# A change to a kernel

A Trainium2 kernel in raw Bass. Each change is traced through the code before it is run; then its result is given, and at the end why.

## The inputs

From the reference program:

~~~python
D_MODEL = 1024
BATCH = 1
SEQ = 256
DEPTH = 1
CHUNK = 64
N_MEM = 256
EPS = 1e-6
SB_HEADS = 8
SB_HEAD_DIM = 64
SB_WIDTH = SB_HEADS * SB_HEAD_DIM
SB_Q_BLOCK = 128
GDN_HEADS = 4
GDN_HEAD_DIM = 128
GDN_WIDTH = GDN_HEADS * GDN_HEAD_DIM
CONV_WIDTH = 4
X_HEADS = 4
X_HEAD_DIM = D_MODEL // X_HEADS
PEER_HEADS = 8
PEER_KEYS = 128
PEER_EXPERTS = PEER_KEYS * PEER_KEYS
PEER_TOPK = 16
PEER_QDIM = 256
PEER_TOKEN_BLOCK = 128
IN_SPLIT_SIZES = (SB_WIDTH, SB_WIDTH, SB_WIDTH, GDN_WIDTH, GDN_WIDTH, GDN_WIDTH, GDN_WIDTH,
                  GDN_HEADS, GDN_HEADS, D_MODEL, D_MODEL)
IN_COLS = 3 * SB_WIDTH + 4 * GDN_WIDTH + 2 * GDN_HEADS + 2 * D_MODEL
GLA_HEADS = 4
GLA_DK = 128
GLA_DV = 128
GLA_LOWRANK = 16
GLA_TAU = 16.0
GLA_QK = GLA_HEADS * GLA_DK
GLA_V = GLA_HEADS * GLA_DV
SGU_GROUPS = 4
SGU_GROUP_DIM = 128
SGU_BLOCK = 128
SGU_W = SGU_GROUPS * SGU_GROUP_DIM
PEER_DKEY = 256
PEER_NKEYS = 128
PEER_EXPERTS_2 = PEER_NKEYS * PEER_NKEYS
def setup_inputs(seed=0):
    out = dict(first_inputs(seed))
    for name, value in second_inputs(seed + 1).items():
        if name != "x":
            out[name + "_2"] = value
    return out
def setup_inputs(seed=0):
    import zlib
    import numpy as np
    out = dict(_drawn_inputs(seed))
    spreads = {}
    factors = {'g_cross': 3.327,
     'g_mem': 2.79,
     'gla_norm_g_2': 67.424,
     'sgu_ln_g_2': 154.462,
     'sgu_ln_b_2': 156.218,
     'sgu_b_2': 74.261,
     'g_peer': 3.065,
     'norm2_g_2': 21.175}
    for name, (base, spread) in spreads.items():
        noise = np.random.default_rng([zlib.crc32(name.encode()), seed]).standard_normal(out[name].shape)
        drawn = base * np.exp(spread * noise) if base else spread * noise
        out[name] = __import__('jax').numpy.asarray(drawn.astype(out[name].dtype))
    for name, factor in factors.items():
        out[name] = (out[name] * factor).astype(out[name].dtype)
    return out
~~~

## The kernel

This version passes the check below. Parts that the changes do not touch are left out, as marked.

~~~python
import concourse.bass as bass
from concourse import mybir
from contextlib import ExitStack
F32 = mybir.dt.float32
F32R = mybir.dt.float32r
BF16 = mybir.dt.bfloat16
F16 = mybir.dt.float16
U32 = mybir.dt.uint32
I32 = mybir.dt.int32
ALU = mybir.AluOpType
AF = mybir.ActivationFunctionType
AX = mybir.AxisListType.X
P = 128
T = 256
D = 1024
KD = D // P
# ... lines 17 to 32 stand in the diff
        self.eng, self.sem, self.count, self.passed = eng, sem, 0, {}
    def wait(self, *tokens):
        for tok in tokens:
            if tok is None:
                continue
            if isinstance(tok, list):
                self.wait(*tok)
                continue
            if isinstance(tok, dict):
                self.wait(*tok.values())
                continue
            sem, value = tok
            if self.passed.get(sem.name, 0) < value:
                self.eng.wait_ge(sem, value)
                self.passed[sem.name] = value
    def done(self, ins):
        ins.then_inc(self.sem, 1)
        self.count += 1
        return (self.sem, self.count)
    def last(self):
        return (self.sem, self.count)
class Slot:
    def __init__(self, sem):
        self.sem, self.count, self.free = sem, 0, []
# ... lines 57 to 64 left out
def program(nc, ctx, I, out):
    def sem(name):
        return ctx.enter_context(nc.semaphore(name))
    PE = Engine(nc.tensor, sem("s_pe"))
    ACT = Engine(nc.scalar, sem("s_act"))
    DVE = Engine(nc.vector, sem("s_dve"))
    POOL = Engine(nc.gpsimd, sem("s_pool"))
    SP = Engine(nc.sync, sem("s_sp"))
    pe, act, dve, pool, sp = nc.tensor, nc.scalar, nc.vector, nc.gpsimd, nc.sync
    def everything():
        return [e.last() for e in (PE, ACT, DVE, POOL)]
# ... lines 76 to 84 left out
    def at(off, shape, dt):
        names[0] += 1
        return nc.alloc_sbuf_tensor_at(f"m{names[0]}", shape, dt, offset=off)
    def new(shape, dt):
        n = 4 if dt in (F32, F32R, U32, I32) else 2
        for s in shape[1:]:
            n *= s
        return at(take(n), shape, dt)
    K = 1024
    X = new([P, 2, D], F32)
    IDF = new([P, P], F32)
    ONES = new([P, P], F32)
    TU2 = new([P, P], F32)
    TS2 = new([P, P], F32)
    SBT = new([P, P], F32)
    NEGT = new([P, P], F32)
    UT_O = top[0]
    NEGS = new([P, P], F32)
    M1N = new([P, P], F32)
    MT = [new([P, P], F32) for _ in range(6)]
    assert top[0] - UT_O == 4 * K
    SEL = new([P, 2, P], F32)
# ... lines 107 to 114 stand in the diff
    COL = new([P, 8], F32)
    ST = new([P, 64], F32)
    SM_O = take(512)
    SMRAW = at(SM_O, [P, 8, 16], F32)
    SMHI = new([P, 8, 16], F32R)
    SMLO = new([P, 8, 16], F32R)
# ... lines 121 to 125 left out
    def q(kb, shape, dt=F32):
        n = 4 if dt in (F32, F32R, U32, I32) else 2
        for s in shape[1:]:
            n *= s
        assert kb * K + n <= Q_SIZE, (kb, shape, Q_SIZE)
        return at(Q_O + int(kb * K), shape, dt)
    RAW = [at(RAW_O + i * 8 * K, [P, 2048], F32) for i in range(3)]
    HI = [at(HL_O + 2 * i * 8 * K, [P, 2048], F32R) for i in range(2)]
    LO = [at(HL_O + (2 * i + 1) * 8 * K, [P, 2048], F32R) for i in range(2)]
    RAW.append(q(67, [P, 2048]))
    IOTI = q(113, [P, P], I32)
    NH = at(N_O, [P, KD, T], F32R)
    NL = at(N_O + 8 * K, [P, KD, T], F32R)
    BANK = [ctx.enter_context(nc.psum_tensor(f"bank{i}", [P, 512], F32)) for i in range(8)]
    bank_free = [[] for _ in range(8)]
# ... lines 141 to 156 left out
    t_x = [load_misc(X[:, b, :], I["x"][0, P * b:P * b + P, :]) for b in range(2)]
# ... lines 158 to 160 left out
    def load_vectors():
# ... lines 162 to 166 left out
        for i, name in enumerate(("g_peer", "norm2_g_2")):
            sp.dma_start(GPN[:, i, :], I[name].rearrange("o (p k) -> (o p) k", k=KD)).then_inc(s_vec, 16)
# ... lines 169 to 171 left out
    def pool_seq(ins):
        tok = POOL.done(ins)
        POOL.wait(tok)
        return tok
    def select(ap, base, cm, pattern, op, fill):
        return pool_seq(pool.affine_select(out=ap, in_=ap, compare_op=op, fill=fill, base=base,
                                           pattern=pattern, channel_multiplier=cm))
    for i, v in enumerate((EPS, 1.0, 0.0)):
        pool_seq(pool.memset(COL[:, i:i + 1], v))
    C_EPS, C_ONE, C_ZERO = COL[:, 0:1], COL[:, 1:2], COL[:, 2:3]
# ... lines 182 to 184 left out
    t_idf = select(IDF[:], 0, 1, [[-1, P]], ALU.not_equal, 1.0)
    t_ones = pool_seq(pool.memset(ONES[:], 1.0))
    t_col = t_ones
    def triangle(tile_, base, cm, step, op):
        pool_seq(pool.memset(tile_[:], 1.0))
# ... lines 190 to 192 left out
    pool_seq(pool.memset(TU2[0:64, 64:128], 0.0))
    pool_seq(pool.memset(TS2[64:128, 0:64], 0.0))
    pool_seq(pool.memset(NEGT[:], 0.0))
    select(NEGT[:], 0, -1, [[1, P]], ALU.is_ge, NEG)
    pool_seq(pool.memset(NEGT[0:64, 64:128], NEG))
    pool_seq(pool.memset(NEGS[:], 0.0))
    select(NEGS[:], 0, 1, [[-1, P]], ALU.is_gt, NEG)
    pool_seq(pool.memset(NEGS[64:128, 0:64], NEG))
    pool_seq(pool.memset(SEL[:], 0.0))
    pool_seq(pool.memset(SEL[0:64, 0, :], 1.0))
    t_const = pool_seq(pool.memset(SEL[64:128, 1, :], 1.0))
    def masks():
        triangle(SBT, 0, 1, -1, ALU.is_ge)
        pool_seq(pool.tensor_copy(IDB[:], IDF[:]))
        pool_seq(pool.memset(M1N[:], 0.0))
        select(M1N[:].rearrange("p (g two) -> p g two", two=2)[:, :, 0], -1, 1, [[-2, 64]], ALU.not_equal, 1.0)
        for lv in range(6):
            s = 1 << lv
            v = MT[lv][:].rearrange("p (g two s) -> p g two s", two=2, s=s)
            pool_seq(pool.memset(MT[lv][:], 0.0))
            pool_seq(pool.memset(v[:, :, 1, :], 1.0))
            select(v, 0, 1, [[-2 * s, P // (2 * s)], [0, 2], [0, s]], ALU.is_ge, 0.0)
            select(v, s - 1, -1, [[2 * s, P // (2 * s)], [0, 2], [0, s]], ALU.is_ge, 0.0)
        pool_seq(pool.memset(SBM[:], -1.0))
        select(SBM[:, 0:128], 0, -1, [[1, P]], ALU.is_gt, 0.0)
        select(SBM[:, 256:384], 0, -1, [[1, P]], ALU.is_gt, 0.0)
        pool_seq(pool.memset(NEGB[:], 0.0))
# ... lines 220 to 228 stand in the diff
        DVE.wait(t)
        bank_free[bank] = [DVE.done(dve.tensor_copy(VT[:, c0:c0 + n], BANK[bank][:, 0:n]))]
        return bank_free[bank][0]
    G_MIX, G_CROSS, G_MEM, G_N1 = (VT[:, 8 * i:8 * i + 8] for i in range(4))
    G_PEER, G_N2 = GPN[:, 0, :], GPN[:, 1, :]
    CONVW = VT[:, 32:80]
    G_GDN = VT[:, 80:81]
    G_GLA = VT[:, 81:85]
    def load_raw(parts, aside=False):
        i = 3 if aside else loads[0] % 3
        loads[0] += not aside
        SP.wait(raw[i].free)
        for c0, k, src in parts:
            n = 1
            for d in src.shape[1:]:
# ... lines 244 to 257 left out
    hl_free = {(j, h): [] for j in range(2) for h in range(2)}
# ... lines 259 to 263 left out
    def split_next():
# ... lines 265 to 275 left out
        ACT.wait(t_load, hl_free[j, h])
        t_hi = ACT.done(act.activation(hi, v, AF.Copy))
        E, e = (POOL, pool) if h in low_by_pool else (DVE, dve)
        E.wait(t_hi, t_load, hl_free[j, h])
# ... lines 280 to 298 left out
        hl_free[key] = [t]
# ... lines 300 to 310 left out
        hl_free[key] = [t]
# ... lines 312 to 357 left out
    def rstd_of(o, ss, t_ss, scale, tmp, bias=None):
# ... lines 359 to 363 left out
        return ACT.done(act.activation(o, tmp, AF.Exp, scale=-0.5, bias=bias))
# ... lines 365 to 381 left out
        return r, ACT.done(act.activation(r, tmp, AF.Exp, scale=-0.5))
# ... lines 383 to 386 left out
    def norm_T(src, t_src, gcol, xs, hi, lo, t_free, banks, toks):
        ss = parts(1)
        t_ss = [squares(src, [t_src[b], t_free], xs, b, 0, D, ss[:, b, :]) for b in range(2)]
        t_sc = [scaled(xs, src, b, t_src[b], (ss[:, b, :], t_ss[b], C_EPS, t_col)) for b in range(2)]
        yield 0.0, 2.0
        yield from transpose_split(xs, t_sc, gcol, hi, lo, t_free, banks, toks)
    def transpose_split(xs, t_sc, gcol, hi, lo, t_free, banks, toks, strided=False):
        t_tr = [None] * 4
        for b in range(2):
            for i in range(4):
                PE.wait(t_idf, bank_free[banks[i]], t_sc[b])
# ... lines 398 to 402 left out
        for k in range(KD):
            i, j = k % 4, k // 4
            v = BANK[banks[i]][:, j * T:j * T + T]
            ACT.wait(t_tr[i], t_free, t_vt, toks.get(k - 4))
# ... lines 407 to 435 left out
    def two(b):
        return BANK[b][:].rearrange("p (c t) -> p c t", c=2)
    def copy_to(dst, name=None, scale=1.0, *waits):
# ... lines 439 to 446 left out
    def sigmoid_to(dst, name, *waits):
        def finish(c, b, t):
            ACT.wait(t, *waits)
            t_e = ACT.done(act.activation(dst(c), two(b), AF.Exp, scale=-1.0))
            ACT.wait(t_e)
# ... lines 452 to 491 left out
    ALOG = q(104.8125, [P, 4])
# ... lines 493 to 514 left out
    def stream_ba():
# ... lines 516 to 518 left out
        t_l = DVE.done(dve.tensor_tensor(SMLO[:, :, 0:8], SMRAW[:, :, 0:8], SMHI[:, :, 0:8].bitcast(F32), ALU.subtract))
        yield 0.0
        PE.wait(t_h, t_l, t_n, bank_free[4])
# ... lines 522 to 524 left out
    def conv_in(c, b, t):
        ACT.wait(t, t_pad, t_vt)
        for i in range(2):
            t_y = ACT.done(act.activation(CT[:, 2 * c + i, :], BANK[b][:, T * i:T * i + T], AF.Identity,
                                          scale=CONVW[:, 36 + 2 * c + i:37 + 2 * c + i], bias=C_ZERO))
# ... lines 530 to 542 left out
        while name not in d:
# ... lines 544 to 554 left out
    KBG, KDEC, VB, QD, DA, DQ, AT, TM, TT, M1, BS = (q8(60.25 + 4 * i) for i in range(11))
# ... lines 556 to 565 left out
    BETA, EB, GX, GA, GL = small(0, 8), small(8, 8), small(16, 8), small(24, 8), small(32, 8)
    GG, NGC, BGE, GC = small(40, 8), small(48, 8), small(56, 8), small(64, 8)
    EX, NEGA = small(72, 32), small(104, 4)
# ... lines 569 to 573 left out
    def gdn_gates():
# ... lines 575 to 577 left out
        bank_free[4] = [t]
# ... lines 579 to 583 left out
        bank_free[5] = [t_bav]
# ... lines 585 to 589 left out
        t_e = ACT.done(act.activation(b4(EB), bav[:, :, 0:4], AF.Exp, scale=-1.0))
        t_a = ACT.done(act.activation(NEGA, ALOG[:], AF.Exp))
        DVE.wait(t_e)
# ... lines 593 to 602 left out
        t_l = ACT.done(act.activation(GL, GA, AF.Ln, bias=C_ONE))
        DVE.wait(t_l)
        t = DVE.done(dve.scalar_tensor_tensor(GL, GX, 0.0, GL, ALU.max, ALU.add))
        DVE.wait(t, t_a)
        t_g = DVE.done(dve.scalar_tensor_tensor(b4(GG), b4(GL), -1.0, NEGA.unsqueeze(1).to_broadcast([P, 2, 4]),
                                                ALU.mult, ALU.mult))
        yield 0.0, 3.0
        PE.wait(t_g, bank_free[5], t_const)
# ... lines 611 to 618 left out
        bank_free[5] = [t_gc]
# ... lines 620 to 652 left out
        gt.update(beta=t_beta, ex=t_ex, bge=t_bge, er=t_er, dec=t_dec)
    def gdn():
        t_c = {}
        for c in range(7):
            if c < 6:
# ... lines 658 to 660 left out
                for j in range(3):
                    for i in range(2):
                        blk = 2 * c + i
                        DVE.wait(t_c[c][i])
# ... lines 665 to 673 left out
            ACT.wait(t_c[c - 1])
# ... lines 675 to 736 left out
        for hb in range(2):
            for src, bnk in ((4, 6), (8, 7)):
# ... lines 739 to 742 left out
                t_tr = PE.done(ins)
                DVE.wait(t_tr, t_bge, t_ex, t_beta)
# ... lines 745 to 759 left out
        def below(lv, E, e):
            E.wait(t_AT, t_qd, t_masks, t_bs_free[lv % 2])
            t_bs[lv] = E.done(e.tensor_tensor(BSS[lv % 2][:], AT[:], MT[lv][:].unsqueeze(1).to_broadcast([P, 8, P]), ALU.mult))
        below(1, DVE, dve)
        POOL.wait(t_AT, t_A, t_qd)
        t = POOL.done(pool.tensor_tensor(TT[:], AT[:], MT[0][:].unsqueeze(1).to_broadcast([P, 8, P]), ALU.mult))
        POOL.wait(t)
# ... lines 767 to 884 left out
        bank_free[bank] = [t_r]
# ... lines 886 to 895 left out
    def stick():
# ... lines 897 to 901 left out
        for h in range(8):
# ... lines 903 to 916 left out
            t_l = ACT.done(act.activation(s1[:], s1[:], AF.Ln, bias=C_ONE))
            DVE.wait(t_l, t_sa[par])
# ... lines 919 to 931 left out
            t_a = ACT.done(act.activation(sa[:], z, AF.Exp))
            bank_free[2] = [t_a]
            yield 1.6, 0.6
            PE.wait(t_a, tok["sbv", pr // 2], bank_free[3] if par == 0 else None)
# ... lines 936 to 957 left out
    def merge(parts, t_parts, gates, mh, ml, t_free, tmp, toks):
# ... lines 959 to 975 left out
        t_g = {}
# ... lines 977 to 1042 left out
    t_ph = everything()
# ... lines 1044 to 1052 left out
    POOL.wait(t_ph)
# ... lines 1054 to 1057 left out
    def softmax():
        t_p = [None] * 8
        for h in range(4):
# ... lines 1061 to 1073 left out
            for tb in range(2):
                t = ACT.done(act.activation(PR[:, 2 * h + tb, :], BANK[b][:, tb * T:tb * T + T], AF.Exp, bias=nb[:, tb:tb + 1],
                                            scale=0.0625, accum_out=sm[:, tb:tb + 1]))
# ... lines 1077 to 1094 left out
    def weighted():
        for h in range(4):
# ... lines 1097 to 1104 left out
            t_hi = ACT.done(act.activation(NH[:, 2 * h:2 * h + 2, :], two(b), AF.Copy))
            DVE.wait(t_hi, t_nq)
            t_lo = DVE.done(dve.tensor_tensor(NL[:, 2 * h:2 * h + 2, :], two(b), NH[:, 2 * h:2 * h + 2, :].bitcast(F32), ALU.subtract))
# ... lines 1108 to 1118 left out
    t_gf1 = load_misc(GF1[:], I["g_final"].unsqueeze(0).to_broadcast([P, D]), t_ph)
# ... lines 1120 to 1124 left out
    split_small()
    run(residual(NH, NL, t_o, XS))
    t_X = tok["X"]
    def peer(gcol, XS, KEYT, t_key, shared, u_name, v_name, gelu, GF, load_gf, plan_next, stats_of, scale_by):
        t_ph = everything()
# ... lines 1130 to 1154 stand in the diff
        GH = q(64, [P, LAG, T])
        o = 64 + LAG
        def one_hots(kb):
            return (q(kb, [P, 2, P, 4], F16), q(kb + 2, [P, 2, 32, 4], F16),
                    q(kb + 2.5, [P, 2, 64, 4], F16))
# ... lines 1160 to 1164 left out
        ATB = q(o + 13, [P, T], F16)
        BTB = q(o + 13.5, [P, T], F16)
        GP = [q(o + 14 + 0.5 * i, [P, T], F16) for i in range(2)]
        UT = at(UT_O, [P, 1024], F32)
        t_n = {}
        run(transpose_split(XS, tok["sc"], gcol, NH, NL, t_ph, (4, 5, 6, 7), t_n, True))
        UH = [HI[0][:, 1024 * i:1024 * i + 1024].rearrange("p (k e) -> p k e", k=KD) for i in range(2)]
        UL = [LO[0][:, 1024 * i:1024 * i + 1024].rearrange("p (k e) -> p k e", k=KD) for i in range(2)]
        VH = [HI[1][:, 1024 * i:1024 * i + 1024] for i in range(2)]
        VL = [LO[1][:, 1024 * i:1024 * i + 1024] for i in range(2)]
# ... lines 1175 to 1181 stand in the diff
        AL += [q(8 * LAST + 2 * i + 1, [P, T], F32R) for i in range(LAST)]
        v_free = {}
        a_free = {}
        def buffer(n):
            return n % 2 if n < 128 - LAST else 2 + n - (128 - LAST)
        ut_free = [t_ph]
# ... lines 1188 to 1190 left out
        def table(name, n):
            t_l, i = load_raw([(0, 2, I[name][0, P * n:P * n + 2 * P, :].rearrange("(i p) d -> p i d", p=P))])
            for j in range(2):
                slots[name, n + j] = (t_l, i, RAW[i][:, 1024 * j:1024 * j + 1024])
        def table_blocks(name, n):
            i = loads[0] % 3
            loads[0] += 1
            SP.wait(raw[i].free)
            for g in range(4):
                t_l = raw[i].load(sp, RAW[i][32 * g:32 * g + 32, :].rearrange("r (j c) -> r j c", c=256),
                                  I[name][0, P * n:P * n + 2 * P, 256 * g:256 * g + 256].rearrange("(j r) c -> r j c", r=32))
            for j in range(2):
                slots[name, n + j] = (t_l, i, RAW[i][:, 1024 * j:1024 * j + 1024])
        u_tok = {}
        def u_front_pe(n):
            if n % 2 == 0:
                table(u_name, n)
            t_l, ri, uv = slots[u_name, n]
            uv = uv.rearrange("p (c k) -> p k c", k=KD)
            j = n % 2
            toks = []
            for i in range(2):
                PE.wait(t_l, bank_free[4 + i])
                for k in range(4):
                    ins = pe.transpose(BANK[4 + i][:, k * P:k * P + P], uv[:, 4 * i + k], IDF[:])
                t = PE.done(ins)
                hi = UH[j][:, 4 * i:4 * i + 4, :].rearrange("p a b -> p (a b)")
                lo = UL[j][:, 4 * i:4 * i + 4, :].rearrange("p a b -> p (a b)")
                w = (UTF_FIRST if n < 2 else UTF)[j][:, 4 * i:4 * i + 4, :].rearrange("p a b -> p (a b)")
                ACT.wait(t, t_ph if n < 2 else utf_free[j])
                t_w = ACT.done(act.activation(w, BANK[4 + i][:], AF.Copy))
                bank_free[4 + i] = [t_w]
                ACT.wait(t_w, u_free[j])
                t_hi = ACT.done(act.activation(hi, w, AF.Copy))
                POOL.wait(t_hi, u_free[j])
                t_lo = POOL.done(pool.tensor_tensor(lo, w, hi.bitcast(F32), ALU.subtract))
                toks += [t_hi, t_lo]
            if n >= 2:
                utf_free[j] = [t_lo]
# ... lines 1230 to 1253 stand in the diff
            b = 6 + n % 2
            PE.wait(u_tok[n], t_n, bank_free[b])
            t = PE.done(mm3(BANK[b][:, 0:T], [(UH[j][:, k, :], UL[j][:, k, :], NH[:, k, :], NL[:, k, :]) for k in range(KD)]))
            u_free[j] = [t]
            ACT.wait(t, gh_free.get(n - LAG), t_ph, u_tok[n % 2] if n > 17 else None)
            t = ACT.done(act.activation(GH[:, n % LAG, :], BANK[b][:, 0:T], AF.Copy if exp_waits[0] else gelu))
            bank_free[b] = [t]
            gh_tok[n] = t
            if exp_waits[0]:
# ... lines 1263 to 1274 stand in the diff
            if n + 1 < BY_PE:
# ... lines 1276 to 1283 stand in the diff
            b = 4 + c % 4
            PE.wait(t_q[c], t_key, bank_free[b])
            for tb in range(2):
                for j in range(2):
# ... lines 1288 to 1292 left out
            t_sc[c] = ACT.done(act.activation(SC[:, :, 2 * c:2 * c + 2, :], BANK[b][:].rearrange("p (b k n) -> p b k n", b=2, k=2), AF.Copy))
            bank_free[b] = [t_sc[c]]
        def query():
            for c in range(9):
                if c == 7:
                    u_free[:] = [[hl_free[0, 0], hl_free[0, 1]]] * 2
                    u_front_pe(0)
                if c < 8:
                    b = next_bank()
# ... lines 1302 to 1308 stand in the diff
                if c < 8:
                    ACT.wait(t)
                    t_q[c] = ACT.done(act.activation(QT[:, 2 * c:2 * c + 2, :].rearrange("p a b -> p (a b)"), BANK[b][:], AF.Copy))
                    bank_free[b] = [t_q[c]]
                yield c
        scr_free = [None] * 4
        def top16(c, tb):
            t1, t3, t4 = [None] * 2, [None] * 2, [None] * 2
            DVE.wait(t_sc[c])
            for j in range(2):
                t1[j] = DVE.done(dve.max(V16[:, tb, 2 * c + j, 0:8], SC[:, tb, 2 * c + j, :]))
            for j in range(2):
                hp, sl = 2 * c + j, 2 * tb + j
                DVE.wait(t1[j], scr_free[sl])
                t3[j] = DVE.done(dve.match_replace(SCR[:, sl, :], V16[:, tb, hp, 0:8], SC[:, tb, hp, :], LOW))
                DVE.done(dve.max_index(IX[:, tb, hp, 0:8], V16[:, tb, hp, 0:8], SC[:, tb, hp, :]))
            for j in range(2):
                DVE.wait(t3[j])
                t4[j] = DVE.done(dve.max(V16[:, tb, 2 * c + j, 8:16], SCR[:, 2 * tb + j, :]))
            for j in range(2):
                hp, sl = 2 * c + j, 2 * tb + j
                DVE.wait(t4[j])
                scr_free[sl] = DVE.done(dve.max_index(IX[:, tb, hp, 8:16], V16[:, tb, hp, 8:16], SCR[:, sl, :]))
# ... lines 1332 to 1335 left out
        for c in query():
            if c > 0:
                ready += [(c - 1, 0), (c - 1, 1)]
            if c > 1:
                for _ in range(2):
# ... lines 1341 to 1350 stand in the diff
                t_16[x] = top16(*x)
                yield 2.0, 0.0
# ... lines 1353 to 1369 stand in the diff
                for h in range(8):
                    t1[h] = DVE.done(dve.max(BV[:, tb, h, 0:8], CAND[:, tb, h, :]))
                for h in range(8):
# ... lines 1373 to 1379 stand in the diff
                for h in range(8):
                    DVE.wait(t4[h])
# ... lines 1382 to 1453 stand in the diff
        def four(ap):
            return ap.rearrange("p (g t) -> p g t", g=2)
        def gates(qr, sets, banks):
            n = len(sets)
            after = qr > 0
            oh_free = oh_frees[n]
            t_oh = {}
            for g in range(T // 8 + 1):
                if g < T // 8:
                    ohn, ohe, ohm = sets[g % n]
                    ts = slice(8 * g, 8 * g + 8)
                    DVE.wait(sel_tok[g // 16], oh_free[g % n], t_ph)
                    t = DVE.done(dve.tensor_tensor(ohe[:], four(ATB[:, ts]).unsqueeze(2).to_broadcast([P, 2, 32, 4]),
                                                   IOR[:, 32 * qr:32 * qr + 32, :].unsqueeze(1).to_broadcast([P, 2, 32, 4]), ALU.is_equal))
                    DVE.done(dve.tensor_tensor(ohn[:], four(BTB[:, ts]).unsqueeze(2).to_broadcast([P, 2, P, 4]),
                                               IOR[:].unsqueeze(1).to_broadcast([P, 2, P, 4]), ALU.is_equal))
                    DVE.wait(t)
                    for j in range(2):
                        t_oh[g] = DVE.done(dve.tensor_tensor(ohm[:, :, 32 * j:32 * j + 32, :], ohe[:],
                                                             four(GP[j][:, ts]).unsqueeze(2).to_broadcast([P, 2, 32, 4]), ALU.mult))
                if g > 0:
                    ohn, ohe, ohm = sets[(g - 1) % n]
                    ts = slice(8 * g - 8, 8 * g)
# ... lines 1477 to 1488 left out
                    ACT.wait(t, g_used.get(qr - 2))
                    gq = G[:, 32 * (qr % 2):32 * (qr % 2) + 32, ts]
                    if after:
                        v = BANK[b][:].rearrange("p (t j i) -> p j i t", t=8, j=2)
                        t = ACT.done(act.activation(gq, v[:, 0], AF.Copy, scale=1.0 / GSCALE))
                        added = (b, t, gq, v[:, 1])
                    else:
                        t = ACT.done(act.activation(gq, BANK[b][:, 0:256].rearrange("p (t i) -> p i t", t=8), AF.Copy,
                                                    scale=1.0 / GSCALE))
# ... lines 1498 to 1509 left out
        def v_act(n):
            j, ax = buffer(n), AX_[n % 2]
            DVE.wait(gh_tok[n], gtok[n // 32], a_free.get(j))
            t_x = DVE.done(dve.tensor_tensor(ax[:], GH[:, n % LAG, :], G[:, n % 64, :], ALU.mult))
            gh_free[n] = t_x
            g_used[n // 32] = t_x
            ACT.wait(t_x, a_free.get(j))
            a_tok[n] = ACT.done(act.activation(AH[j][:], ax[:], AF.Copy))
        def v_act_low(n):
            j = buffer(n)
            DVE.wait(a_tok[n])
            t_al = DVE.done(dve.tensor_tensor(AL[j][:], AX_[n % 2][:], AH[j][:].bitcast(F32), ALU.subtract))
            a_tok[n] = [a_tok[n], t_al]
        def v_split(n):
            if n % 2 == 0:
                table(v_name, n)
            t_l, ri, vv = slots[v_name, n]
            j = buffer(n)
            toks = []
            for dh in range(2):
                cs = slice(512 * dh, 512 * dh + 512)
                ACT.wait(t_l, v_free.get((j, dh)), utf_free[0], utf_free[1], g_used.get(2))
                t_hi = ACT.done(act.activation(VH[j][:, cs], vv[:, cs], AF.Copy))
                E, e = (DVE, dve) if n > 98 and dh == 0 else (POOL, pool)
                E.wait(t_hi, v_free.get((j, dh)))
                toks.append([t_hi, E.done(e.tensor_tensor(VL[j][:, cs], vv[:, cs], VH[j][:, cs].bitcast(F32), ALU.subtract))])
            if n % 2 == 1:
                raw[ri].free = [toks[0][1], toks[1][1]]
# ... lines 1538 to 1550 left out
            a_free[j] = PE.last()
        t_dve = t_pe = 0.0
        for d, p in chain(select16(), gates(0, OH_FIRST, (0, 1, 3))):
            t_dve += d
# ... lines 1555 to 1565 stand in the diff
        g_used[-1] = DVE.last()
        v_act(0)
        u_step()
        v_act_low(0)
        next(steps)
        u = u_done[0]
        for m in range(128):
# ... lines 1573 to 1578 left out
            for _ in range(2 if m in (30, 62) else 1):
                next(steps, None)
            if m < 127:
                v_act_low(m + 1)
# ... lines 1583 to 1589 stand in the diff
            if m in (115, 116):
                split_next()
            if m < 128 - LAST:
                v_back(m)
# ... lines 1594 to 1598 left out
            if u < 128:
                u_back(u)
                u += 1
                if u == 128:
                    for h in range(2):
                        hl_free[0, h] = u_free[0] + u_free[1]
            if m == 106:
                act.preload_act_table_set("natural_log_exp_and_others")
        for _ in range(3):
# ... lines 1608 to 1610 left out
        t_x, t_ss, t_xg, t_sg = ([[], []] for _ in range(4))
        ACT.wait(raw[3].free)
        DVE.wait(raw[3].free)
        def added(tb, i):
# ... lines 1615 to 1618 left out
            t = DVE.done(dve.tensor_tensor(v, v, BANK[b][:, c0 % 512:c0 % 512 + n], ALU.add))
            bank_free[b] = [t]
            t_x[tb].append(t)
            t_ss[tb].append(squares(X, t, JUNK, tb, c0, n, ss[:, tb, i:i + 1]))
        def gained(tb, i):
            c0, n = pieces[tb][i]
            DVE.wait(t_x[tb][i], t_gf)
# ... lines 1626 to 1632 left out
        def scale(tb, st):
# ... lines 1634 to 1666 left out
    t_sc, r1 = [], []
# ... lines 1668 to 1687 left out
    t_ph = everything()
# ... lines 1689 to 1718 left out
    for b, (XG, ms, t_ms) in enumerate(r1):
        r, t_r = rstd((ms, t_ms, C_EPS, t_col))
        POOL.wait(t_sc[b], t_r)
# ... lines 1722 to 1745 left out
        bank_free[4] = [t]
# ... lines 1747 to 1764 left out
        for tb in range(2):
# ... lines 1766 to 1779 left out
        for tb in range(2):
# ... lines 1781 to 1787 left out
        bank_free[6] = [t_dec]
        t_d = [None, None]
        for tb in range(2):
# ... lines 1791 to 1797 left out
        for tb in range(2):
# ... lines 1799 to 1832 left out
        for tb in range(2):
# ... lines 1834 to 1837 left out
    def sgu():
# ... lines 1839 to 1846 left out
        t_c = []
        for tb in range(2):
# ... lines 1849 to 1853 left out
        for tb in range(2):
# ... lines 1855 to 1860 left out
        for tb in range(2):
# ... lines 1862 to 1907 left out
_OUTS = [((1, 256, 1024), "float32")]
def kernel(**inputs):
# ... lines 1910 to 1919 left out
    shape, dtype = _OUTS[0]
# ... lines 1921 to 1924 left out
~~~

## The check

Each version is built for the chip and then run in the instruction-level simulator with its race detector on. The run must end, and the outputs must be finite and agree with the reference within bounds. A version can fail by a data race, a semaphore race, a deadlock, NaN or inf, wrong values, a read of memory that it has not written, or a refusal by the build. The simulator fills memory that was never written with NaN and refuses most reads of bytes that still belong to an earlier tile.

## Change 1, to the kernel above

~~~diff
--- before.py
+++ after.py
@@ -17,16 +17,12 @@
 EPS = 1e-6
 NEG = -1.0e30
 LOW = -3.0e38
-NCAND = [16 // (i + 1) for i in range(16)]
-COFF = [sum(NCAND[:i]) for i in range(16)]
-NC50 = sum(NCAND)
-NCAND8 = [8 // (i + 1) for i in range(8)]
-COFF8 = [sum(NCAND8[:i]) for i in range(8)]
-NC20 = sum(NCAND8)
+PAIRS = ((0, 1, 16, 0), (1, 3, 8, 16), (4, 4, 4, 40), (8, 8, 1, 56))
+SLOTS = 64
 LAG = 25
 LAST = 3
-BY_PE = 26
-MARGIN = 4.0
+BY_PE = 15
+MARGIN = 2.0
 GSCALE = 32768.0
 class Engine:
     def __init__(self, eng, sem):
@@ -107,8 +103,7 @@
     SBM = new([P, 384], F32)
     NEGB = new([P, P], BF16)
     IDB = new([P, P], BF16)
-    IOTA = new([P, NC50], F32)
-    IOTA8 = new([P, NC20], F32)
+    IOC = new([P, 16, 8], F16)
     IOR = new([P, P, 4], F16)
     VT = new([P, 88], F32)
     GPN = new([P, 2, KD], F32)
@@ -220,9 +215,7 @@
         return select(NEGB[:], 0, -1, [[1, P]], ALU.is_gt, NEG)
     def counts():
         pool_seq(pool.iota(IOTI[:], [[1, P]], base=0, channel_multiplier=0))
-        pool_seq(pool.tensor_copy(IOTA[:], IOTI[:, 0:NC50]))
-        for i in range(8):
-            pool_seq(pool.tensor_copy(IOTA8[:, COFF8[i]:COFF8[i] + NCAND8[i]], IOTI[:, COFF[i]:COFF[i] + NCAND8[i]]))
+        pool_seq(pool.tensor_copy(IOC[:], IOTI[:, 0:16].unsqueeze(2).to_broadcast([P, 16, 8])))
         return pool_seq(pool.tensor_copy(IOR[:], IOTI[:].unsqueeze(2).to_broadcast([P, P, 4])))
     def vectors(row0, n, c0, bank):
         t = PE.done(pe.transpose(BANK[bank][:, 0:n], VROW[row0][0:n, :], IDF[0:n, 0:n]))
@@ -1130,25 +1123,22 @@
         DVE.wait(t_counts)
         G = q(0, [P, 64, T])
         QT = q(0, [P, 16, T])
-        EQ = q(0, [P, 64 * NC50])
         SC = q(16, [P, 2, 16, P])
-        CAND = q(40, [P, 2, 8, NC50])
-        EID = q(43.25, [P, 2, 8, NC50])
-        CAN2 = q(46.5, [P, 8, NC50])
-        EID8 = q(62.5, [P, 8, NC20])
+        CAND = q(40, [P, 2, 8, SLOTS])
+        CAN2 = q(44, [P, 8, SLOTS])
         SCR = q(48.25, [P, 4, P])
         V16 = q(50.25, [P, 2, 16, 16])
         IX = q(52.25, [P, 2, 16, 16], U32)
-        IXF = q(54.25, [P, 2, 16, 16])
         BV = q(56.25, [P, 2, 8, 16])
         BP = q(57.25, [P, 2, 8, 16], U32)
         CV = q(58.25, [P, 2, 8, 16])
-        BPF = q(59.25, [P, P])
-        EXF = q(59.75, [P, P])
-        EXI = q(60.25, [P, P], I32)
-        EXA = q(60.75, [P, P], I32)
-        AF_ = q(61.25, [P, P])
-        BF_ = q(61.75, [P, P])
+        EV = q(16, [P, 16, 16, 8], F16)
+        EV8 = q(20, [P, 2, 8, 16, 8], F16)
+        IXD = q(24, [P, 2, 16, 16, 2], F16)
+        CODE = q(26, [P, 2, 8, 2, 16], F16)
+        SLOT = [q(27 + 0.5 * i, [P, 2, 8, 16], F16) for i in range(6)]
+        SHR = [q(60.25 + i, [P, 2, 8, 16], U32) for i in range(2)]
+        AB = q(30, [P, 2, 8, 16])
         GS = q(62.25, [P, 2, 16])
         XG = q(72, [P, 2, D])
         JUNK, JUNKG = q(64, [P, 2, D]), q(80, [P, 2, D])
@@ -1175,7 +1165,7 @@
         UTF = [at(HL_O + 16 * K + 4 * K * i, [P, KD, P], F32) for i in range(2)]
         UTF_FIRST = [q(82 + 4 * i, [P, KD, P], F32) for i in range(2)]
         u_free = [None] * 2
-        utf_free = [None] * 2
+        utf_free = [[], []]
         VH += [q(8 * i, [P, 1024], F32R) for i in range(LAST)]
         VL += [q(8 * i + 4, [P, 1024], F32R) for i in range(LAST)]
         AH += [q(8 * LAST + 2 * i, [P, T], F32R) for i in range(LAST)]
@@ -1230,24 +1220,28 @@
             if n % 2 == 1:
                 raw[ri].free = [t]
             u_tok[n] = toks
+        def ut_of(n):
+            return (UTF[n % 2][:].rearrange("p k e -> p (k e)"), utf_free[n % 2]) if n < LAG else (UT[:], ut_free)
         def u_front_dve(n):
             if n % 2 == 0:
                 table_blocks(u_name, n)
             t_l, ri, uv = slots[u_name, n]
             j = n % 2
-            DVE.wait(t_l, ut_free[0])
-            t = DVE.done(dve.transpose(UT[:].rearrange("p (k e r) -> p e k r", k=KD, e=4),
+            ut, free = ut_of(n)
+            DVE.wait(t_l, free)
+            t = DVE.done(dve.transpose(ut.rearrange("p (k e r) -> p e k r", k=KD, e=4),
                                        uv.rearrange("p (e c k) -> p e k c", k=KD, e=4)))
             if n % 2 == 1:
                 raw[ri].free = [t]
             ACT.wait(t, u_free[j])
-            u_tok[n] = ACT.done(act.activation(UH[j].rearrange("p k e -> p (k e)"), UT[:], AF.Copy))
-        def u_low_dve(n):
+            u_tok[n] = ACT.done(act.activation(UH[j].rearrange("p k e -> p (k e)"), ut, AF.Copy))
+        def u_low(n, E, e):
             j = n % 2
-            DVE.wait(u_tok[n], u_free[j])
-            t = DVE.done(dve.tensor_tensor(UL[j].rearrange("p k e -> p (k e)"), UT[:],
-                                           UH[j].rearrange("p k e -> p (k e)").bitcast(F32), ALU.subtract))
-            ut_free[0] = t
+            ut, free = ut_of(n)
+            E.wait(u_tok[n], u_free[j])
+            t = E.done(e.tensor_tensor(UL[j].rearrange("p k e -> p (k e)"), ut,
+                                       UH[j].rearrange("p k e -> p (k e)").bitcast(F32), ALU.subtract))
+            free[:] = [t]
             u_tok[n] = [u_tok[n], t]
         def u_back(n):
             j = n % 2
@@ -1263,12 +1257,12 @@
                 plain.append(n)
         exp_waits = [True]
         plain = []
+        u_done = [0]
         def late_gelu():
-            exp_waits[0] = False
-            for n in plain:
+            if plain and not exp_waits[0]:
+                n = plain.pop(0)
                 ACT.wait(gh_tok[n])
                 gh_tok[n] = ACT.done(act.activation(GH[:, n % LAG, :], GH[:, n % LAG, :], gelu))
-        u_done = [0]
         def u_step():
             n = u_done[0]
             u_done[0] += 1
@@ -1276,8 +1270,9 @@
                 u_front_pe(n + 1)
             else:
                 u_front_dve(n + 1)
-                u_low_dve(n + 1)
+                u_low(n + 1, POOL, pool)
             u_back(n)
+            late_gelu()
         t_sc = {}
         t_q = {}
         def scores(c):
@@ -1302,7 +1297,7 @@
                     half_T(b, 0, NH, NL, t_n)
                     t = half_T(b, 1, NH, NL, t_n)
                 else:
-                    utf_free[:] = [[hl_free[1, 0], hl_free[1, 1]]] * 2
+                    utf_free[:] = [[hl_free[1, 0], hl_free[1, 1]] for _ in range(2)]
                     u_step()
                 if c > 0:
                     scores(c - 1)
@@ -1341,10 +1336,10 @@
                     x = ready.pop(0)
                     t_16[x] = top16(*x)
         low_by_pool[:] = [1]
-        t_last_score = t_sc[7]
         t_gf = load_gf()
         plan_next()
         sel_tok = {}
+        t_trs = {}
         def select16():
             while ready:
                 x = ready.pop(0)
@@ -1353,17 +1348,13 @@
             t_e = {}
             for tb in range(2):
                 DVE.wait([t_16[c, tb] for c in range(8)])
-                t = DVE.done(dve.tensor_copy(IXF[:, tb], IX[:, tb]))
                 v = V16[:, tb].rearrange("p (h s) k -> p h s k", s=2)
-                iv = IXF[:, tb].rearrange("p (h s) k -> p h s k", s=2)
-                for i in range(8):
-                    n = NCAND[i]
-                    DVE.done(dve.tensor_tensor(CAND[:, tb, :, COFF[i]:COFF[i] + n], v[:, :, 0, i:i + 1].to_broadcast([P, 8, n]),
-                                               v[:, :, 1, 0:n], ALU.add))
-                t_c = DVE.done(dve.tensor_tensor(CAND[:, tb, :, COFF[8]:NC50], v[:, :, 0, 8:16],
-                                                 v[:, :, 1, 0:1].to_broadcast([P, 8, 8]), ALU.add))
-                DVE.wait(t)
-                t = DVE.done(dve.tensor_scalar(iv[:, :, 0, :], iv[:, :, 0, :], 128.0, None, ALU.mult))
+                for i, ni, nj, o in PAIRS:
+                    shape = [P, 8, ni, nj]
+                    t_c = DVE.done(dve.tensor_tensor(CAND[:, tb, :, o:o + ni * nj].rearrange("p h (i j) -> p h i j", i=ni),
+                                                     v[:, :, 0, i:i + ni].unsqueeze(3).to_broadcast(shape),
+                                                     v[:, :, 1, 0:nj].unsqueeze(2).to_broadcast(shape), ALU.add))
+                t_ix = DVE.done(dve.tensor_copy(IXD[:, tb], IX[:, tb].rearrange("p h c -> p c h").unsqueeze(3).to_broadcast([P, 16, 16, 2])))
                 yield 1.5, 0.0
                 t1, t3, t4 = [None] * 8, [None] * 8, [None] * 8
                 DVE.wait(t_c)
@@ -1373,7 +1364,7 @@
                     DVE.wait(t1[h])
                     DVE.done(dve.max_index(BP[:, tb, h, 0:8], BV[:, tb, h, 0:8], CAND[:, tb, h, :]))
                     t3[h] = DVE.done(dve.match_replace(CAN2[:, h, :], BV[:, tb, h, 0:8], CAND[:, tb, h, :], LOW))
-                yield 3.0, 0.0
+                yield 3.3, 0.0
                 for h in range(8):
                     DVE.wait(t3[h])
                     t4[h] = DVE.done(dve.max(BV[:, tb, h, 8:16], CAN2[:, h, :]))
@@ -1382,72 +1373,88 @@
                     t_i = DVE.done(dve.max_index(BP[:, tb, h, 8:16], BV[:, tb, h, 8:16], CAN2[:, h, :]))
                 DVE.wait(t_i)
                 t_e[tb] = DVE.done(dve.tensor_tensor(CV[:, tb], BV[:, tb], BV[:, tb, :, 0:1].to_broadcast([P, 8, 16]), ALU.subtract))
-                yield 2.0, 0.0
+                yield 2.4, 0.0
+            PN, F4, F8, M0, M1, M2 = (x[:] for x in SLOT)
+            IA, JB = CODE[:, :, :, 0, :], CODE[:, :, :, 1, :]
+            t8 = DVE.done(dve.tensor_scalar(SHR[0][:], BP[:], 3, None, ALU.logical_shift_right))
+            t4 = DVE.done(dve.tensor_scalar(SHR[1][:], BP[:], 2, None, ALU.logical_shift_right))
+            DVE.done(dve.tensor_copy(PN, BP[:]))
+            DVE.wait(t8)
+            t8 = DVE.done(dve.tensor_copy(F8, SHR[0][:]))
+            DVE.wait(t4)
+            t4 = DVE.done(dve.tensor_copy(F4, SHR[1][:]))
+            DVE.wait(t8)
+            t8 = DVE.done(dve.tensor_scalar(F8, F8, -1.0, 0.0, ALU.add, ALU.max))
+            DVE.wait(t4, t8)
+            t = DVE.done(dve.scalar_tensor_tensor(F4, F4, -6.0, F8, ALU.add, ALU.max))
+            yield 2.0, 0.0
+            DVE.wait(t)
+            t_ia = DVE.done(dve.scalar_tensor_tensor(IA, PN, -48.0, F4, ALU.add, ALU.max))
+            DVE.wait(t_ia)
+            t1 = DVE.done(dve.tensor_scalar(M1, IA, 8.0, 8.0, ALU.mult, ALU.add))
+            t2 = DVE.done(dve.tensor_scalar(M2, IA, 4.0, 24.0, ALU.mult, ALU.add))
+            DVE.wait(t1)
+            t1 = DVE.done(dve.scalar_tensor_tensor(M0, IA, 16.0, M1, ALU.mult, ALU.min))
+            DVE.wait(t2)
+            t2 = DVE.done(dve.scalar_tensor_tensor(M2, IA, 48.0, M2, ALU.add, ALU.min))
+            DVE.wait(t1, t2)
+            t = DVE.done(dve.tensor_tensor(M0, M0, M2, ALU.min))
+            DVE.wait(t)
+            t_jb = DVE.done(dve.tensor_tensor(JB, PN, M0, ALU.subtract))
+            yield 2.3, 0.0
             for tb in range(2):
-                iv = IXF[:, tb].rearrange("p (h s) k -> p h s k", s=2)
-                t_bp = DVE.done(dve.tensor_copy(BPF[:], BP[:, tb].rearrange("p h k -> p (h k)")))
-                for i in range(8):
-                    n = NCAND[i]
-                    DVE.done(dve.tensor_tensor(EID[:, tb, :, COFF[i]:COFF[i] + n], iv[:, :, 0, i:i + 1].to_broadcast([P, 8, n]),
-                                               iv[:, :, 1, 0:n], ALU.add))
-                t_id = DVE.done(dve.tensor_tensor(EID[:, tb, :, COFF[8]:NC50], iv[:, :, 0, 8:16],
-                                                  iv[:, :, 1, 0:1].to_broadcast([P, 8, 8]), ALU.add))
-                yield 1.5, 0.0
-                for i in range(4):
-                    n = NCAND8[i]
-                    DVE.done(dve.tensor_tensor(EID8[:, :, COFF8[i]:COFF8[i] + n], iv[:, :, 0, i:i + 1].to_broadcast([P, 8, n]),
-                                               iv[:, :, 1, 0:n], ALU.add))
-                t_id8 = DVE.done(dve.tensor_tensor(EID8[:, :, COFF8[4]:NC20], iv[:, :, 0, 4:8],
-                                                   iv[:, :, 1, 0:1].to_broadcast([P, 8, 4]), ALU.add))
-                bpf = BPF[:].rearrange("p (h k) -> p h k", h=8)
-                exf = EXF[:].rearrange("p (h k) -> p h k", h=8)
-                DVE.wait(t_bp, t_last_score)
-                for k0, n, iota, ids, t_i in ((0, NC20, IOTA8, EID8, t_id8), (8, NC50, IOTA, EID[:, tb], t_id)):
-                    ev = EQ[:, 0:64 * n].rearrange("p (h k c) -> p h k c", h=8, k=8)
-                    t = DVE.done(dve.tensor_tensor(ev, bpf[:, :, k0:k0 + 8].unsqueeze(3).to_broadcast([P, 8, 8, n]),
-                                                   iota[:].unsqueeze(1).unsqueeze(1).to_broadcast([P, 8, 8, n]), ALU.is_equal))
-                    yield 0.067 * n, 0.0
-                    DVE.wait(t, t_i)
-                    t = DVE.done(dve.tensor_tensor(ev, ev, ids[:].unsqueeze(2).to_broadcast([P, 8, 8, n]), ALU.mult))
-                    yield 0.067 * n, 0.0
-                    DVE.wait(t)
-                    t_x = DVE.done(dve.tensor_reduce(exf[:, :, k0:k0 + 8], ev, AX, ALU.add))
-                    DVE.wait(t_x)
-                    yield 0.067 * n, 0.0
-                    if tb == 0 and k0 == 0:
-                        ACT.wait(t_e[1], t_e[0])
-                        t_exp = ACT.done(act.activation(CV[:], CV[:], AF.Exp))
-                        late_gelu()
-                t2 = DVE.done(dve.tensor_copy(EXI[:], EXF[:]))
+                code = CODE[:, tb].rearrange("p h s k -> p (h s) k")
+                DVE.wait(t_jb, t_ix)
+                t_q = {}
+                for e, k0, n in ((EV[:], 8, 16), (EV8[:, 0], 0, 8)):
+                    t_q[n] = DVE.done(dve.tensor_tensor(e, code[:, :, k0:k0 + 8].unsqueeze(1).to_broadcast([P, n, 16, 8]),
+                                                        IOC[:, 0:n, :].unsqueeze(2).to_broadcast([P, n, 16, 8]), ALU.is_equal))
+                for e, k0, n in ((EV[:], 8, 16), (EV8[:, 0], 0, 8)):
+                    v = e.rearrange("p c h (k two) -> p (c h) k two", two=2)
+                    DVE.wait(t_q[n])
+                    t_q[n] = DVE.done(dve.tensor_tensor(
+                        v, v, IXD[:, tb, 0:n].rearrange("p c h two -> p (c h) two").unsqueeze(2).to_broadcast([P, 16 * n, 4, 2]), ALU.mult))
+                yield 3.5, 0.0
+                DVE.wait(t_q[16])
+                t = DVE.done(dve.tensor_tensor(EV8[:, 1], EV[:, 0:8], EV[:, 8:16], ALU.add))
+                if tb == 0:
+                    ACT.wait(t_e[0], t_e[1])
+                    t_exp = ACT.done(act.activation(CV[:], CV[:], AF.Exp))
+                    exp_waits[0] = False
+                DVE.wait(t, t_q[8])
+                e4 = EV[:].rearrange("p c h k -> p (c h k)")[:, 0:1024].rearrange("p (g c h k) -> p g c h k", g=2, h=16, c=4)
+                t = DVE.done(dve.tensor_tensor(e4, EV8[:, :, 0:4], EV8[:, :, 4:8], ALU.add))
+                DVE.wait(t)
+                e2 = EV[:].rearrange("p c h k -> p (c h k)")[:, 1024:1536].rearrange("p (g c h k) -> p g c h k", g=2, h=16, c=2)
+                t = DVE.done(dve.tensor_tensor(e2, e4[:, :, 0:2], e4[:, :, 2:4], ALU.add))
                 DVE.wait(t_exp)
-                t = DVE.done(dve.tensor_reduce(GS[:, tb, 0:8], CV[:, tb], AX, ALU.add))
-                DVE.wait(t2)
-                t3 = DVE.done(dve.tensor_scalar(EXA[:], EXI[:], 7, None, ALU.logical_shift_right))
+                t_s = DVE.done(dve.tensor_reduce(GS[:, tb, 0:8], CV[:, tb], AX, ALU.add))
                 DVE.wait(t)
+                for sd in range(2):
+                    e1 = e2.rearrange("p g c (h s) k -> p g c h s k", s=2)[:, :, :, :, sd]
+                    t_a = DVE.done(dve.tensor_tensor(AB[:, sd].rearrange("p h (g k) -> p g h k", g=2), e1[:, :, 0], e1[:, :, 1], ALU.add))
+                DVE.wait(t_s)
                 t = DVE.done(dve.reciprocal(GS[:, tb, 8:16], GS[:, tb, 0:8]))
-                DVE.wait(t3)
-                t2 = DVE.done(dve.tensor_scalar(EXI[:], EXI[:], 127, None, ALU.bitwise_and))
-                t_a = DVE.done(dve.tensor_copy(AF_[:], EXA[:]))
                 DVE.wait(t)
                 t_g = DVE.done(dve.tensor_tensor(BV[:, tb], CV[:, tb], GS[:, tb, 8:16].unsqueeze(2).to_broadcast([P, 8, 16]), ALU.mult))
-                DVE.wait(t2)
-                t_b = DVE.done(dve.tensor_copy(BF_[:], EXI[:]))
-                yield 4.0, 0.0
-                PE.wait(t_g, t_a, t_b, bank_free[2])
-                pe.transpose(BANK[2][:, 0:P], AF_[:], IDF[:])
-                pe.transpose(BANK[2][:, P:2 * P], BF_[:], IDF[:])
+                yield 3.2, 0.0
+                PE.wait(t_g, t_a, bank_free[2])
+                pe.transpose(BANK[2][:, 0:P], AB[:, 0].rearrange("p h k -> p (h k)"), IDF[:])
+                pe.transpose(BANK[2][:, P:2 * P], AB[:, 1].rearrange("p h k -> p (h k)"), IDF[:])
                 t_tr = PE.done(pe.transpose(BANK[2][:, 2 * P:3 * P], BV[:, tb].rearrange("p h k -> p (h k)"), IDF[:]))
-                DVE.wait(t_tr)
-                cs = slice(tb * P, tb * P + P)
-                ACT.wait(t_tr, t_ph)
-                ACT.done(act.activation(ATB[:, cs], BANK[2][:, 0:P], AF.Copy))
-                ACT.done(act.activation(BTB[:, cs], BANK[2][:, P:2 * P], AF.Copy))
-                t_1 = ACT.done(act.activation(GP[0][:, cs], BANK[2][:, 2 * P:3 * P], AF.Copy, scale=GSCALE))
-                DVE.wait(t_1, t_ph)
-                t_3 = DVE.done(dve.scalar_tensor_tensor(GP[1][:, cs], BANK[2][:, 2 * P:3 * P], GSCALE, GP[0][:, cs],
-                                                        ALU.mult, ALU.subtract))
-                bank_free[2] = [t_3]
-                sel_tok[tb] = [t_1, t_3]
+                t_trs[tb] = t_tr
+                gate_rows(tb)
+        def gate_rows(tb):
+            cs = slice(tb * P, tb * P + P)
+            ACT.wait(t_trs[tb], t_ph)
+            ACT.done(act.activation(ATB[:, cs], BANK[2][:, 0:P], AF.Copy))
+            ACT.done(act.activation(BTB[:, cs], BANK[2][:, P:2 * P], AF.Copy))
+            t_1 = ACT.done(act.activation(GP[0][:, cs], BANK[2][:, 2 * P:3 * P], AF.Copy, scale=GSCALE))
+            DVE.wait(t_trs[tb], t_1, t_ph)
+            t_3 = DVE.done(dve.scalar_tensor_tensor(GP[1][:, cs], BANK[2][:, 2 * P:3 * P], GSCALE, GP[0][:, cs],
+                                                    ALU.mult, ALU.subtract))
+            bank_free[2] = [t_3]
+            sel_tok[tb] = [t_1, t_3]
         gtok = {}
         g_used = {}
         oh_frees = {len(x): [None] * len(x) for x in (OH, OH_FIRST)}
@@ -1555,11 +1562,12 @@
             t_pe += p
             while t_pe + MARGIN < t_dve and u_done[0] < LAG - 1:
                 t_pe += 3.5 if u_done[0] + 1 < BY_PE else 2.6
-                t_dve += 0.0 if u_done[0] + 1 < BY_PE else 2.4
+                t_dve += 0.0 if u_done[0] + 1 < BY_PE else 1.2
                 u_step()
-        print(t_dve, t_pe, u_done[0])
         while u_done[0] < LAG - 1:
             u_step()
+        while plain:
+            late_gelu()
         v_split(0)
         steps = chain(gates(1, OH, (4, 5)), gates(2, OH, (4, 5)), gates(3, OH, (4, 5)))
         next(steps)
@@ -1583,7 +1591,7 @@
                 if u < 128:
                     v_split(m + 1)
             if u + 1 < 128:
-                u_low_dve(u + 1)
+                u_low(u + 1, DVE, dve)
             if m == 111:
                 raw[3].free = [gh_free[110]]
                 load_next(True)
~~~

### Trace

**Step 1. Hunks in order.**
- Constants: `PAIRS` and `SLOTS = 64` replace `NCAND`/`COFF`. `BY_PE` goes 26 to 15, `MARGIN` 4.0 to 2.0.
- `IOTA`/`IOTA8` (280 bytes per partition) become `IOC` (256 bytes), filled in `counts`.
- Scratch: `EV`, `EV8`, `IXD`, `CODE`, `SLOT`, `AB` at 16 to 31 KiB over `SC`. `CAND` at 40 to 44, `CAN2` at 44 to 46, `SHR` at 60.25 to 62.25.
- `utf_free` becomes two separate lists.
- `u_front_dve` and `u_low` use `UTF[n % 2]` for `n < LAG`, otherwise `UT`. `u_low` takes its engine as an argument.
- `late_gelu` does one block per call, and `u_step` calls it.
- `select16` gets a new candidate grid, new decode arithmetic and an f16 one-hot tree. `gate_rows` is split out.
- The drive loop gets a cost constant and a drain of `plain`; the main loop calls `u_low(u + 1, DVE, dve)`.

**Step 2. Candidate grid: is every slot written?** `PAIRS` fills 0 to 15 (1x16), 16 to 39 (3x8), 40 to 55 (4x4) and 56 to 63 (8x1). All 64 slots are covered without overlap, and every pair with (i+1)(j+1) <= 16 is present. `DVE.wait(t_c)` precedes the `max` reads. The operands have three free dims, as the removed `[P, 8, 8, n]` ops did.

**Step 3. Decode of slot to (i, j).** `F8 = max(p>>3 - 1, 0)`, then `F4 = max(p>>2 - 6, F8)`, then `IA = max(p - 48, F4)`. At p = 15: -3, 0, -33, so 0. At p = 16: F8 = 1, IA = 1. At p = 39: 3, 3, -9, so 3. At p = 40: 4. At p = 55: 7, 5, 7, so 7. At p = 63: 9, 6, 15, so 15. The base is min(16i, 8i+8, 4i+24, i+48): i = 0 gives 0, 1 gives 16, 3 gives 32, 4 gives 40, 8 gives 56. All are right. Every dependent pair has a `DVE.wait` on its token or on a later DVE token; f16 holds these integers exactly.

**Step 4. Do the new overlays collide with `SC`?** `IXD` for tb = 0 lies at 24 to 25 KiB, which is `SC` tb = 1, c = 0. It is written after `DVE.wait([t_16[c, tb] for c in range(8)])`. The loop over `query()` appends (c, 0) before (c, 1) and `ready.pop(0)` keeps that order, so the token of (7, 0) counts past (0, 1). `CODE`, `SLOT`, `EV` and `AB` are written after the tb = 1 waits as well, so all reads of `SC` precede them.

**Step 5. The tree.** `EV` is 4096 bytes. `EV8[:, 1]` sums its halves; `e4` goes to `EV` elements 0 to 1023 after `DVE.wait(t, t_q[8])`; `e2` to 1024 to 1535 after `DVE.wait(t)`; `AB` gets the last sum. For tb = 1, `EV` and `AB` are rewritten after `gate_rows(0)` has made DVE wait on `t_trs[0]`, and PE waited on `t_a` before that. `e4` has four named free dims, but c, h and k are contiguous and make one run; whether the builder folds them is not printed. ACT's first write to `G` follows a PE matmul that follows one-hots issued after all this work, so these bytes are free by then.

**Step 6. Do `utf_free` lists alias?** `free[:] = [t]` mutates in place, and the new comprehension makes two separate lists. `u_front_pe` rebinds `utf_free[j]`, and `ut_of` looks it up on each call. For n = 24 the tile is `UTF[0]`; n = 25 takes `UT`. `v_split` waits `utf_free[0], utf_free[1]` before writing `VH`, which shares those bytes. `u_low` on POOL waits `u_tok[n]` and touches SBUF only.

**Step 7. `late_gelu`.** One block is popped per `u_step` once `exp_waits[0]` is False, with `ACT.wait(gh_tok[n])`. `while plain: late_gelu()` empties the list before `v_act(0)`; `exp_waits[0] = False` is set at tb = 0 of `select16`, so that loop ends.

**Step 8. `BY_PE = 15`: which loader fills the rows for each n?** Both fronts load two blocks at a time, only on an even n:
`if n % 2 == 0: table(u_name, n)` in `u_front_pe`, and `if n % 2 == 0: table_blocks(u_name, n)` in `u_front_dve`. `u_step` branches on `if n + 1 < BY_PE:`.
- First trip, front of 1: 1 < 15, so PE, with rows loaded by `table` at front 0.
- Front of 14: 14 < 15, so PE. 14 is even, so `table(u_name, 14)` fills `slots` for 14 and 15.
- Front of 15: not below 15, so DVE. 15 is odd, so there is no load; it takes `slots[u_name, 15]`, filled by `table`.
- Front of 16: DVE, and `table_blocks` loads 16 and 17.
With the old value 26 the switch fell on an even n, so the layouts agreed.

**Step 9. Are the two layouts the same to the DVE transpose?** `table` puts expert row p on partition p, with columns d = 0 to 1023. `table_blocks` puts, on partition 32g + r, column e*256 + x, the value of row 32e + r at d = 256g + x. The transpose reads `"p (e c k) -> p e k c"` and writes `"p (k e r) -> p e k r"`. The Trainium skill's Vector engine page says that DVE transposes independent 32x32 blocks, and that a full 128x128 transpose does not exist there.

With the block layout, the output at partition 32g + c, column (k, e, r) is row 32e + r at d = 8(32g + c) + k, which is what `UH` should hold. With `table`'s layout the same output is row 32g + r at d = 256e + 8c + k. Only g = e agrees; at g = 0, e = 1 row r stands where row 32 + r should. Three quarters of `UH[1]` and `UL[1]` for block 15 are misplaced.

The values are finite and were loaded, so no unwritten read arises. `u_back(15)` multiplies them with `NH`, and `GH` for experts 1920 to 2047 is wrong. Each token selects 8*16 = 128 experts from 16384, about one from this block on average, and the wrong activation goes through `ax = GH * G` into `X`. Both calls of `peer` do this.

**Step 10. Is the buffer release still ordered?** Front 15 sets `raw[ri].free = [t]` with t from DVE, while PE's transposes of block 14 read the same `RAW` buffer. The waits of front 15's DVE transpose are `t_l` and `utf_free[1]` (POOL, block 13), neither of which covers PE on 14. The reload comes at n = 20, three loads later, and its `SP.wait` sees only that DVE token. If steps 13 and 14 fall within `gates`, a DVE wait on `oh_free` between them may cover PE's reads; if both fall in the tail loop, nothing printed does. A race is therefore possible here but depends on the interleaving.

**Step 11. Forecast.** The decode, overlays and free lists hold. The fault is the odd `BY_PE`: block 15 is loaded row-wise and transposed as if blocked. That is wrong on every schedule and leaves finite numbers. The unordered `RAW` reuse of step 10 is only possible, so it ranks second. The version is expected to fail with values that differ from the reference.

Verdict before the run: it gives wrong values (chance of passing: 5 in 100).

### Result

The version failed with a data race.

~~~text
RaceCondition: Single-core race (core 0)
WRITE(m30_78) without proper synchronization with prior op READ(m30_78) which is PE instruction #3657, but this WRITE is only synchronized with PE instructions through #3608. The current op is SDMA packets on HWDGE queue of SP (qSPDynamicHW) engines 0,1,2,3,4,5,6,7,8,9,10,11,12,13,14,15 (#95 on engine 0).
Prior Instruction I-7096 :  PE Matmult wait:S[s_raw1]>=368 out=[dt.float32@bank4_set:[[512, 128], [1, 128]]] in=[dt.float32@m2_50_set:[[128, 128], [1, 128]], dt.float32@m30_78_set:[[2048, 128], [8, 128]]] start_tensor_calc=True stop_tensor_calc=True is_transpose=True tile_size=(128, 128) tile_position=(0, 0) 
Current Instruction I-7671 :  SP DMACopy wait:S[s_dve]>=677 out=[dt.float32@m30_78_set:[[2048, 32], [256, 8], [1, 256]]] in=[dt.float32@in_peer_u_dram_set+2621440:[[1024, 32], [32768, 8], [1, 256]]] queue=qSPDynamicHW mode=Copy oob_is_err=True cce_op=AluOpType.bypass single_packet=False ant_dge_precooked=True  update:S[s_raw1]+=16
~~~

## Trying a fix

Step 10 found this. PE I-7096 is a block 14 transpose reading `m30_78`; SP I-7671, offset 2621440 = 2560*1024, reloads it for block 20. Its `s_dve` wait leaves PE #3657 uncovered. An even `BY_PE` gives each load one reader engine, and cures step 9's layout mismatch too.

~~~diff
--- before.py
+++ after.py
@@ -22,5 +22,5 @@
 LAG = 25
 LAST = 3
-BY_PE = 15
+BY_PE = 16
 MARGIN = 2.0
 GSCALE = 32768.0
~~~

Fronts 14 and 15 both run on PE over rows from `table`, and front 15 releases the buffer with PE's later token. Front 16 starts with its own `table_blocks`, so all later pairs are read by DVE in the layout it expects. The new count shifts the interleaving with `gates` by one step and adds no bytes. What remains is a fault hidden behind the race, in the `select16` decode or in parts left out. Chance of passing: 88 in 100.

The patched version passed the check.

The pass confirms that an even `BY_PE` removes the race. It cures the fault: blocks 14 and 15 both go through `u_front_pe`, so the release token covers both readers. That the layout error is gone follows from the code; no run tested it apart from the race. The patch gives up one block of the move from PE to DVE. By the printed code `BY_PE = 14` would also keep each pair on one path. The patched version was not run on a chip.

## Why change 1 failed

A buffer's release must cover every reader; the rule comes from the code and the race message. Before the change `BY_PE = 26` left block 25 on PE too, and its later PE token, set as `raw[ri].free`, covered block 24's reads.

A chip could be harmed too: the DMA may overwrite rows PE is still reading, because the Trainium skill describes the engines as parallel unless a semaphore orders them.

The trace in hindsight. Step 10 left its finding open: "A race is therefore possible here but depends on the interleaving." It supposed that a DVE wait on `oh_free` might cover the PE reads and did not pursue it. Such cover would be accidental, resting on where the drive loop placed the steps.

Step 11 then ranked the wrong values first. The race detector stops the run at the DMA for block 20, while outputs are compared only after the run ends, so a race on that DMA is met earlier.

The layout fault of steps 8 and 9 stands by the code, though no run shows it. The patched version does not have it: 16 is even, so `table` loads blocks 14 and 15 for PE and `table_blocks` loads 16 and 17 for DVE.

To carry over. When a switch-over constant moves between two paths that load and release buffers in pairs, check its parity: the release token at the end of a pair must cover the reads of both members, on whichever engines they run, and each member must be read in the layout in which the pair was loaded.
